# A change to a kernel

A Trainium2 kernel in raw Bass. Each change is traced through the code before it is run; then its result is given, and at the end why.

## The inputs

From the reference program:

~~~python
D_MODEL = 1024
BATCH = 1
SEQ = 512
DEPTH = 1
D_MIX = D_MODEL
D_A = D_MIX // 2
D_B = D_MIX - D_A
CHUNK = 128
H_A = 4
HD_A = D_A // H_A
H_B = 4
HD_B = D_B // H_B
CONV_W = 31
D_FF = 4 * D_MODEL
IN_COLS = 2 * D_A + 2 * D_B
EPS = 1e-6
HEAD_DIM = 64
DSA_HEADS = 8
DIFF_HEADS = 4
DIFF_DIM = 64
IDX_HEADS = 8
IDX_DIM = 64
TOPK_MAX = 256
D_FF_2 = 4 * D_MODEL
ROPE_THETA = 10000.0
Q_BLOCK = 128
NEG = -1e30
DSA_W = DSA_HEADS * HEAD_DIM
DIFF_W = DIFF_HEADS * 2 * DIFF_DIM
MIX_W = DSA_W + DIFF_W
IN_SIZES = (DSA_W, DSA_W, DSA_W,
            IDX_HEADS * IDX_DIM, IDX_DIM, IDX_HEADS,
            DIFF_W, DIFF_W, DIFF_W)
IN_COLS_2 = int(sum(IN_SIZES))
SPLIT_POINTS = tuple(int(v) for v in np.cumsum(IN_SIZES)[:-1])
f32 = jnp.float32
_drawn_inputs = setup_inputs
def setup_inputs(seed=0):
    out = dict(first_inputs(seed))
    for name, value in second_inputs(seed + 1).items():
        if name != "x":
            out[name + "_2"] = value
    return out
def setup_inputs(seed=0):
    import zlib
    import numpy as np
    out = dict(_drawn_inputs(seed))
    spreads = {}
    factors = {'sgu_ln_g': 9.54,
     'sgu_ln_b': 23.607,
     'conv_ln_b': 3.391,
     'g_post_mix_2': 3.989,
     'g_pre_mlp_2': 12.617,
     'g_post_mlp_2': 45.136,
     'g_diff_sub_2': 12.129,
     'lambda_q1_2': 43.528,
     'lambda_k1_2': 200.0,
     'lambda_q2_2': 2.781,
     'sgu_b': 3.059}
    for name, (base, spread) in spreads.items():
        noise = np.random.default_rng([zlib.crc32(name.encode()), seed]).standard_normal(out[name].shape)
        drawn = base * np.exp(spread * noise) if base else spread * noise
        out[name] = __import__('jax').numpy.asarray(drawn.astype(out[name].dtype))
    for name, factor in factors.items():
        out[name] = (out[name] * factor).astype(out[name].dtype)
    return out
~~~

## The kernel

This version passes the check below. Parts that the changes do not touch are left out, as marked.

~~~python
from contextlib import ExitStack
import math
import numpy as np
import concourse.bass as bass
from concourse import mybir
F32 = mybir.dt.float32
F32R = mybir.dt.float32r
ALU = mybir.AluOpType
ACT = mybir.ActivationFunctionType
P = 128
D = 1024
S = 512
KT = D // P
TB = S // P
FF = 4 * D
FT = FF // P
FH = FT // 2
TAPS = 31
PAD = TAPS - 1
POOL_TAPS = 10
# ... lines 21 to 24 left out
EPS = 1e-6
NEG = -1e30
TAKEN = -3e38
LAM_INIT = 0.8 - 0.6 * math.exp(0.0)
IDX_SCALE = (8 ** -0.5) * (64 ** -0.5)
# ... lines 30 to 36 stand in the diff
C_OUT1 = C_U + 4
C_FF1 = C_OUT1 + 8
C_IDXK = C_FF1 + 4 * FH
# ... lines 40 to 46 left out
C_FF2 = C_OUT2 + 8
CHUNKS = C_FF2 + 4 * FH
E_V, E_U, E_OUT1 = 8, 12, 16
E_FF1 = E_OUT1 + 16
# ... lines 51 to 55 left out
E_FF2 = E_OUT2 + 16
# ... lines 57 to 63 left out
PIECES = {20: 2, 21: 2, 24: 2, 27: 2, 30: 2, 31: 2, 32: 2}
# ... lines 65 to 75 left out
def pieces_at(n):
    if n < min(PIECES):
        return range(0)
    first = sum(PIECES.get(m, 3) for m in range(min(PIECES), n))
# ... lines 80 to 88 left out
    return n + 1 if n < DIFF_TILES else DIFF_TILES + 2 * (n - DIFF_TILES + 1)
def turns_of(n):
    return range(1 if n < DIFF_TILES else 2)
# ... lines 92 to 98 stand in the diff
NCOLS = _at
ROW_BS, ROW_LAM = 0, S
NROWS = S + 4 * HD
def build(nc, a):
    ctx = ExitStack()
    with ctx:
        place = [nc.sbuf_base + (-nc.sbuf_base) % 64]
        def size(shape):
            return 4 * int(np.prod(shape[1:]))
        def at(name, shape, dt, offset):
            return nc.alloc_sbuf_tensor_at(name, shape, dt, offset=offset)
        def sb(name, shape, dt=F32):
            offset = place[0]
            place[0] += size(shape) + (-size(shape)) % 32
            return at(name, shape, dt, offset)
# ... lines 114 to 120 stand in the diff
        wl = [sb(f"wl{i}", [P, 1024], F32R) for i in range(SLOTS)]
        uh_at = place[0]
        uh = sb("uh", [P, FH, S], F32R)
        ul_at = place[0]
        ul = sb("ul", [P, FH, S], F32R)
        ident = sb("ident", [P, P])
# ... lines 127 to 129 left out
        inv = sb("inv", [P, 2])
        eps = sb("eps", [P, TB])
        cols = sb("cols", [P, NCOLS])
        rb = sb("rb", [P, S])
# ... lines 134 to 139 stand in the diff
        tmp = [sb(f"tmp{i}", [P, S]) for i in range(4)]
        tmb = [sb(f"tmb{i}", [P, S]) for i in range(4)]
        ss2 = tmp[2]
        rb2 = ss
# ... lines 144 to 152 left out
        behind = place[0]
# ... lines 154 to 168 left out
        qa = at("qa", [P, 4, S], F32, uh_at + 24576)
        va = at("va", [P, TB, 512], F32, ul_at)
        vd = at("vd", [P, TB, 512], F32, ul_at + 8192)
# ... lines 172 to 178 stand in the diff
        sinr = at("sinr", [P, S], F32, behind + 12288)
        probs5 = at("probs5", [P, S], F32, behind + 8192)
        probs6 = at("probs6", [P, S], F32, behind + 14336)
        probs = [probs4[:, i] for i in range(4)] + [probs5[:], probs6[:]]
        pT = [[tmp[3], vd[:, 0]], [tmb[2], vd[:, 1]]]
        turn_bank = [3, 0]
# ... lines 185 to 192 stand in the diff
        sq_bank = [bank[6], bank[3]]
# ... lines 194 to 202 stand in the diff
            sem("cols_loaded"), sem("rows_loaded"), sem("sguw_loaded"), sem("tables_loaded"))
        raw_loaded = [sem(f"raw_loaded{i}") for i in range(SLOTS)]
        high_ready, split_ready, chunk_done = sem("high_ready"), sem("split_ready"), sem("chunk_done")
        slot_open = sem("slot_open")
        half_high, half_split = sem("half_high"), sem("half_split")
        consts_ready, table_loaded, sguw_masked = sem("consts_ready"), sem("table_loaded"), sem("sguw_masked")
        sums_done, sd_ready, rn_ready, bc_done, bc_used = (
            sem("sums_done"), sem("sd_ready"), sem("rn_ready"), sem("bc_done"), sem("bc_used"))
        xh_ready, xl_ready, sq_ready, sq_added = sem("xh_ready"), sem("xl_ready"), sem("sq_ready"), sem("sq_added")
        xg_ready, x1_ready, part_done, conv_pool = sem("xg_ready"), sem("x1_ready"), sem("part_done"), sem("conv_pool")
        x1_kept, tap_ready, first_even_done = sem("x1_kept"), sem("tap_ready"), sem("first_even_done")
        evacuated, down_out = sem("evacuated"), sem("down_out")
        dve_chain = sem("dve_chain")
# ... lines 216 to 222 left out
        mixa_high, mixa_low, mixb_high, mixb_low = (
            sem("mixa_high"), sem("mixa_low"), sem("mixb_high"), sem("mixb_low"))
        square_ready, uh_ready, ul_ready = sem("square_ready"), sem("uh_ready"), sem("ul_ready")
        natural_done, even_out_done = sem("natural_done"), sem("even_out_done")
        gain_ready, second_mean, lam_dots, x3_ready = (
            sem("gain_ready"), sem("second_mean"), sem("lam_dots"), sem("x3_ready"))
        tables_scaled, rope_step, rope_ready = sem("tables_scaled"), sem("rope_step"), sem("rope_ready")
        rope_moved = [sem("rope_moved_even"), sem("rope_moved_odd")]
        ki_ready, ki_moved, wi_transposed, wnat_ready = (
            sem("ki_ready"), sem("ki_moved"), sem("wi_transposed"), sem("wnat_ready"))
        logit_done, relu_out, score_step, top_step = (
            sem("logit_done"), sem("relu_out"), sem("score_step"), sem("top_step"))
        scores_done, shifted, exp_done, probs_ready, turned, pT_ready, pv_done, o_kept = (
# ... lines 236 to 246 stand in the diff
        @block.sync
        def _(sp):
            stream = a["wstream"]
            for k in range(KT):
                if k == 0:
                    sp.dma_start(raw[0][:, 0:512], stream[0][:, 0:512]).then_inc(half_loaded, 16)
                sp.dma_start(x[:, k], a["xT"][k]).then_inc(x_loaded[k], 16)
                if k == 3:
                    sp.dma_start(raw[0][:, 512:], stream[0][:, 512:]).then_inc(raw_loaded[0], 16)
                if k == 4:
                    sp.dma_start(raw[1][:], stream[1]).then_inc(raw_loaded[1], 16)
            for c in (2, 3):
                sp.dma_start(raw[c][:], stream[c]).then_inc(raw_loaded[c], 16)
# ... lines 260 to 268 left out
            def move_rope(g, dst, m):
                sp.wait_ge(rope_ready, g + 1)
                if g == 7:
                    sp.wait_ge(logit_done, 24)
# ... lines 273 to 281 left out
                if n in MOVES_AFTER:
                    g = MOVES_AFTER[n]
                    move_rope(g, (qa, ka)[g % 2], (g - 6) // 2)
# ... lines 285 to 305 stand in the diff
            nc.gpsimd.memset(mask[:], 0.0).then_inc(consts_ready, 1)
            nc.gpsimd.memset(center[:], -1.0 / P).then_inc(consts_ready, 1)
            pool.wait_ge(consts_ready, 3)
# ... lines 309 to 315 left out
            nc.gpsimd.memset(inv[:, 0:1], 1.0 / D).then_inc(consts_ready, 1)
            nc.gpsimd.memset(inv[:, 1:2], 1.0 / P).then_inc(consts_ready, 1)
# ... lines 318 to 416 left out
            for n in range(second_round * SLOTS, second_round * SLOTS + SLOTS):
                split_chunk(n)
                if n == C_FF2 + 3:
                    x4_squares()
# ... lines 421 to 433 stand in the diff
            def three(out, wh_, wl_, mh, ml, start, stop):
                mm(out, wh_, mh, start=start, stop=False)
                mm(out, wh_, ml, start=False, stop=False)
                return mm(out, wl_, mh, start=False, stop=stop)
            def chunk_transposed(s, out, mh, ml, operand=None, tiles0=0, start=True, stop=True, hooks={},
                                 tokens=slice(0, S)):
                for k in range(8):
                    if operand is not None:
                        pe.wait_ge(operand[0], operand[1] + k + 1)
                    ks = slice(k * P, k * P + P)
                    last = three(out, wh[s][:, ks], wl[s][:, ks], mh[:, tiles0 + k, tokens], ml[:, tiles0 + k, tokens],
                                 start and k == 0, stop and k == 7)
                    if k in hooks:
                        hooks[k]()
                last.then_inc(chunk_done, 1)
            def group_natural(n0, b0, before, between=()):
                for j in range(4):
                    s = (n0 + j) % SLOTS
                    pe.wait_ge(split_ready, n0 + j + 1)
                    for t in range(TB):
                        out = bank[(b0 + t) % 4][:]
                        ts = slice(t * P, t * P + P)
                        if j == 0:
                            pe.wait_ge(evacuated, before + t + 1)
                        for kk in range(2):
                            k = 2 * j + kk
                            ws = slice(kk * 512, kk * 512 + 512)
# ... lines 461 to 468 left out
            def several(n0, banks, tiles0, between=None, evacuated_before=None, lag=0):
                for turn in range(8 + lag * (len(banks) - 1)):
                    for c, b in enumerate(banks):
# ... lines 472 to 475 left out
                        ks = slice(k * P, k * P + P)
# ... lines 477 to 496 left out
            def norm_sums(i, src, which, ready, count, src2=None):
                if i >= 1:
                    pe.wait_ge(bc_used, i)
                pe.wait_ge(ready, count)
                for t in range(TB):
                    last = mm(NB[:, t:t + 1], src[:, t * P:t * P + P], inv[:, which:which + 1],
                              start=True, stop=True)
                if src2 is not None:
                    for t in range(TB):
                        last = mm(NB[:, 4 + t:5 + t], src2[:, t * P:t * P + P], inv[:, which:which + 1],
                                  start=True, stop=True)
                last.then_inc(sums_done, 1)
            def head_sums(h):
                at = 4 * (h % 2)
# ... lines 511 to 536 left out
            def norm_spread(i):
                pe.wait_ge(rn_ready, i + 1)
                r = rn1[:] if i == 6 else rn[:, 4:8] if i in (9, 11) else rn[:, 0:4]
                spread(NB, r).then_inc(bc_done, 1)
# ... lines 541 to 589 left out
            def out1_first(o):
# ... lines 591 to 597 left out
                for k in range(4):
                    pe.wait_ge(mixa_high, k + 1)
                    ws = slice(k * 256 + o % 2 * P, k * 256 + o % 2 * P + P)
                    mm(bank[o % 4][:], wh[n % SLOTS][:, ws], uh[:, k], start=k == 0, stop=False)
                    mm(bank[o % 4][:], wl[n % SLOTS][:, ws], uh[:, k], start=False, stop=False)
                for k in range(4):
                    pe.wait_ge(mixa_low, k + 1)
                    ws = slice(k * 256 + o % 2 * P, k * 256 + o % 2 * P + P)
                    last = mm(bank[o % 4][:], wh[n % SLOTS][:, ws], ul[:, k], start=False, stop=k == 3)
                last.then_inc(chunk_done if o % 2 else first_even_done, 1)
            def out1_heads(o, ks):
                for k in ks:
# ... lines 610 to 615 left out
                    ws = slice(i * P, i * P + P)
# ... lines 617 to 622 left out
            def out1_last(o):
                n = C_OUT1 + 7
                if o == 0:
                    pe.wait_ge(split_ready, n + 1)
                    pe.wait_ge(mixb_low, 4)
                if o == 3:
                    pe.wait_ge(evacuated, E_OUT1 + 2 * KT)
                if o >= 4:
                    pe.wait_ge(xl_ready, KT + o - 3)
                ws = slice(o * P, o * P + P)
                last = three(bank[X1_BANKS[o % 4]][:], wh[n % SLOTS][:, ws], wl[n % SLOTS][:, ws], uh[:, 7], ul[:, 7],
                             True, True)
                last.then_inc(chunk_done if o == 7 else part_done, 1)
# ... lines 636 to 653 left out
            norm_spread(4)
            for o in range(4, 8):
# ... lines 656 to 679 stand in the diff
                            chunk_transposed((up0 + c) % SLOTS, bank[c][:], xh, xl)
                    dn0 = up0 + FH
# ... lines 682 to 701 stand in the diff
                    pe.wait_ge(down_out, 16)
                else:
# ... lines 704 to 761 left out
            def turn(n):
# ... lines 763 to 800 left out
            def out2_part(o, k, slot, out):
                pe.wait_ge(xl_ready, 3 * KT + (k + 4) % 8 + 1)
                ws = slice(k % 4 * 256 + o % 2 * P, k % 4 * 256 + o % 2 * P + P)
# ... lines 804 to 819 left out
            def project_part(c, k0, k1):
# ... lines 821 to 824 left out
                for k in range(k0, k1):
                    ks = slice(k * P, k * P + P)
# ... lines 827 to 853 left out
            def out2(m, ks):
# ... lines 855 to 860 left out
                for o in (2 * m, 2 * m + 1):
# ... lines 862 to 865 left out
                    if ks[-1] == 3:
                        last.then_inc(chunk_done if o % 2 else even_out_done, 1)
# ... lines 868 to 872 left out
            out2(3, range(4))
            pe.wait_ge(evacuated, E_OUT2 + 8 + 5)
# ... lines 875 to 936 stand in the diff
            act.dma_start(cols[:, 0:8], a["cols"][:, 0:8]).then_inc(gain1_loaded, 16)
            act.dma_start(cols[:, 8:], a["cols"][:, 8:]).then_inc(cols_loaded, 16)
            act.wait_ge(consts_ready, 11)
            A(soft[:, 0:1], eps[:, 0:1], ACT.Sqrt).then_inc(table_loaded, 1)
            def norm_sd(i):
                act.wait_ge(sums_done, i + 1 if i < 7 else i)
                A(sd[:, 0:TB], NB[:, 0:TB], ACT.Sqrt, bias=eps[:, 0:1]).then_inc(sd_ready, 1)
            def norm_sd_last(i):
                act.wait_ge(sums_done, i)
                A(sd[:, 0:TB], NB[:].rearrange("p (a b) -> p a b", a=TB)[:, :, 0], ACT.Sqrt).then_inc(sd_ready, 1)
            def norm_rb(i, out):
                act.wait_ge(bc_done, i + 1)
                A(out[:], NB[:], ACT.Copy).then_inc(bc_used, 1)
            squares = [0]
            def square(src, scale=1.0):
                i = squares[0]
                if i >= 2:
                    act.wait_ge(sq_added, i - 1)
                A(sq[i % 2][:], src, ACT.Square, scale=scale).then_inc(sq_ready, 1)
                squares[0] += 1
# ... lines 957 to 1046 left out
            def hidden(e0, u0):
                for h in range(2):
                    with act.Fori(0, FH // 4) as r:
                        for c in range(4):
                            act.wait_ge(evacuated, r * 4 + (e0 + h * FH + c + 1))
                            if u0 or h:
                                act.wait_ge(ul_ready, r * 4 + (u0 + h * FH + c - 3))
                            A(tmb[c][:], tmp[c][:], ACT.Square).then_inc(square_ready, 1)
                            A(uh[:, bass.ds(r * 4 + c, 1), :].rearrange("p a n -> p (a n)"), tmp[c][:], ACT.Square
                              ).then_inc(uh_ready, 1)
# ... lines 1057 to 1115 left out
            def exp(n):
                diff, h, tb = tile_of(n)
                N = (tb + 1) * P
                for e in range(2):
# ... lines 1120 to 1122 left out
                    A(probs[slot][:, 0:N], probs[slot][:, 0:N], ACT.Exp, scale=-1.0, bias=soft[:, slot:slot + 1],
                      accum_out=total).then_inc(exp_done, 1)
# ... lines 1125 to 1190 left out
            def keep_x4(k):
                act.wait_ge(xl_ready, 4 * KT + k + 1)
                A(x[:, k], x4_bank[k % 3][:], ACT.Copy).then_inc(x4_kept, 1)
            for k in range(KT):
                act.wait_ge(x4_ready, k + 1)
                A(xh[:, k], x4_bank[k % 3][:], ACT.Copy, scale=col("pre_mlp", k)).then_inc(xh_ready, 1)
                if k:
                    keep_x4(k - 1)
                    act.wait_ge(x4_kept, k)
                    square(x[:, k - 1])
            keep_x4(KT - 1)
            act.wait_ge(x4_kept, KT)
# ... lines 1203 to 1234 stand in the diff
            chain = [0]
            def link(ins):
                chain[0] += 1
                ins.then_inc(dve_chain, 1)
                dve.wait_ge(dve_chain, chain[0])
            def mul(out, p, q):
                return V.tensor_tensor(out, p, q, ALU.mult)
            squares = [0]
            lows = [0]
            def add_square(acc, first, out=None):
                i = squares[0]
                dve.wait_ge(sq_ready, i + 1)
                if first:
                    V.tensor_copy(acc[:], sq[i % 2][:]).then_inc(sq_added, 1)
                else:
                    dve.wait_ge(sq_added, i)
                    V.tensor_tensor((acc if out is None else out)[:], acc[:], sq[i % 2][:], ALU.add).then_inc(sq_added, 1)
                squares[0] += 1
# ... lines 1253 to 1297 left out
            def conv(taps):
                for i in range(steps[0], steps[0] + taps):
                    j, t = DVE_TAPS[i]
                    first = t - (POOL_TAPS if j == 3 else 0)
# ... lines 1302 to 1305 left out
                    acc = conv_acc[i % 2][:]
# ... lines 1307 to 1311 left out
                        ins = V.tensor_scalar(acc, src, w, col("conv_b", j), ALU.mult, ALU.add)
# ... lines 1313 to 1383 left out
            def out1_last(k):
                if k == 7:
                    dve.wait_ge(chunk_done, C_OUT1 + 8)
                else:
                    dve.wait_ge(part_done, 6 + k + 1)
                if k == 0:
                    dve.wait_ge(evacuated, E_OUT1 + 2 * KT)
                out = x1_bank[k % 4][:]
                V.tensor_tensor(out, out, x[:, k], ALU.add).then_inc(x1_ready, 1)
# ... lines 1393 to 1475 left out
            def x1_square(k):
                i = squares[0]
                dve.wait_ge(sq_ready, i + 1)
                if k == 0:
                    V.tensor_copy(NB[:], sq[i % 2][:]).then_inc(sq_added, 1)
                else:
                    dve.wait_ge(sq_added, i)
                    V.tensor_tensor(NB[:] if k < KT - 1 else ss[:], sq[i % 2][:], NB[:], ALU.add).then_inc(sq_added, 1)
# ... lines 1484 to 1486 left out
            for k in range(KT):
                if k < KT - 2:
                    out1_last(k + 2)
                x1_low(k)
# ... lines 1491 to 1523 stand in the diff
            dve.wait_ge(gain_ready, 1)
            for k in range(KT):
                down_tile(k, C_FF1 + 3 * FH, x, 8)
                low_part(k, x[:, k], fgp[:, k:k + 1])
                if k == 0:
                    dve.wait_ge(uh_ready, 2 * FH)
# ... lines 1530 to 1553 left out
            b0 = bank[0]
# ... lines 1555 to 1563 left out
            def rope_first(g, n, first):
# ... lines 1565 to 1569 left out
                cs = rope_tokens(g)
                mul(tmp[0][:, cs], first[:, cs], cosr[:, cs]).then_inc(rope_step, 1)
                mul(tmb[3][:, cs], first[:, cs], sinr[:, cs]).then_inc(evacuated, 1)
            def rope_second(g, n, second):
                dve.wait_ge(chunk_done, n + 2)
                cs = rope_tokens(g)
                mul(tmp[1][:, cs], second[:, cs], sinr[:, cs]).then_inc(rope_step, 1)
                mul(tmp[2][:, cs], second[:, cs], cosr[:, cs]).then_inc(evacuated, 1)
            def rope_join(g, out0):
# ... lines 1579 to 1581 left out
                cs = rope_tokens(g)
# ... lines 1583 to 1776 left out
                    x4_scale(k + 2)
            squares[0] += KT
# ... lines 1779 to 1838 stand in the diff
    f = {k: np.asarray(v) for k, v in inputs.items()}
    f32 = np.float32
    def columns(v):
        return np.reshape(v, (-1, P)).T
    def tiles(w, n):
        k, m = w.shape
        return w.reshape(k // P, P, m // n, n).transpose(2, 1, 0, 3).reshape(m // n, P, -1)
    def natural(w):
        return w.reshape(4, 2, P, 512).transpose(0, 2, 1, 3).reshape(4, P, 1024)
    def halves(w):
# ... lines 1849 to 1856 stand in the diff
    glu = np.stack([tiles(val, P), tiles(gate, P)], axis=1).reshape(8, P, 1024)
    w2 = f["w_in_2"][0]
    at = np.cumsum([0, 512, 512, 512, 512, 64, 8, 512, 512, 512])
    q_a, k_a, v_a, q_i, k_i, w_i, q_d, k_d, v_d = (w2[:, at[i]:at[i + 1]] for i in range(9))
    idxk = np.concatenate([k_i, w_i, np.zeros((D, P - 72), f32)], axis=1)
# ... lines 1862 to 1875 stand in the diff
    freq = (f32(1.0) / np.power(f32(10000.0), np.arange(0, HD, 2, dtype=f32) / f32(HD))).astype(f32)
    angle = (np.arange(S, dtype=f32)[:, None] * freq[None, :]).T
    arrays = {
        "xT": f["x"][0].T.reshape(KT, P, S),
# ... lines 1880 to 1885 stand in the diff
    }
    arrays = {n: np.ascontiguousarray(v) for n, v in arrays.items()}
    assert arrays["wstream"].shape[0] == CHUNKS and arrays["cols"].shape == (P, NCOLS)
# ... lines 1889 to 1895 stand in the diff
~~~

## The check

Each version is built for the chip and then run in the instruction-level simulator with its race detector on. The run must end, and the outputs must be finite and agree with the reference within bounds. A version can fail by a data race, a semaphore race, a deadlock, NaN or inf, wrong values, a read of memory that it has not written, or a refusal by the build. The simulator fills memory that was never written with NaN and refuses most reads of bytes that still belong to an earlier tile.

## Change 1, to the kernel above

~~~diff
--- before.py
+++ after.py
@@ -30,7 +30,6 @@
 ATT_SCALE = 64 ** -0.5
 SLOTS = 4
 WARM_MIDDLE = 3
-POOL_TILES = 2
 C_GLU = 0
 C_V = C_GLU + 8
 C_U = C_V + 4
@@ -92,7 +91,7 @@
 COLS = {}
 _at = 0
 for _name, _n in (("norm1", 8), ("norm2", 8), ("final", 8), ("pre_mix", 8), ("post_mix", 8),
-                  ("pre_mlp", 8), ("post_mlp", 8), ("conv_b", 4), ("conv_g", 4), ("conv_lb", 4),
+                  ("pre_mlp", 8), ("conv_b", 4), ("conv_g", 4), ("conv_lb", 4),
                   ("diff_g", 1), ("sgu_g", 4), ("sgu_lb", 4), ("conv_w", 4 * TAPS)):
     COLS[_name] = _at
     _at += _n
@@ -114,7 +113,9 @@
         def sem(name):
             return ctx.enter_context(nc.semaphore(name))
         x = sb("x", [P, KT, S])
+        xh_at = place[0]
         xh = sb("xh", [P, KT, S], F32R)
+        xl_at = place[0]
         xl = sb("xl", [P, KT, S], F32R)
         raw = [sb(f"raw{i}", [P, 1024]) for i in range(SLOTS)]
         wh = [sb(f"wh{i}", [P, 1024], F32R) for i in range(SLOTS)]
@@ -134,6 +135,9 @@
         ss = sb("ss", [P, S])
         sq = [sb(f"sq{i}", [P, S]) for i in range(2)]
         sd = sb("sd", [P, 8])
+        row_squares = sb("row_squares", [P, 8])
+        row_bias = sb("row_bias", [P, TB])
+        row_factor = sb("row_factor", [P, 8])
         rn = sb("rn", [P, 8])
         rn1 = sb("rn1", [P, TB])
         fgp = sb("fgp", [P, KT])
@@ -172,7 +176,11 @@
         ropey = at("ropey", [P, 2, 2, S], F32, ul_at + 16384)
         probs4 = at("probs4", [P, 4, S], F32, ul_at + 24576)
         ym = at("ym", [P, KT, S], F32, uh_at + 8192)
-        y = at("y", [P, KT, S], F32, behind)
+        y0 = at("y0", [P, TB, 512], F32, behind)
+        post = at("post", [P, D], F32, behind + 8192)
+        x4b = at("x4b", [P, 4, TB, KT, 32], F32, xh_at)
+        x4r = at("x4r", [P, TB, KT, 4, 32], F32, xl_at)
+        x4rows = x4r[:].rearrange("p t k b j -> p t (k b j)")
         work = at("work", [P, TB, S], F32, behind)
         ki = at("ki", [P, S], F32, behind + 8192)
         cosr = at("cosr", [P, S], F32, behind + 10240)
@@ -185,8 +193,6 @@
         relus = [sq[0], sq[1], tmb[2], tmp[3]]
         kept = [tmb[0], tmb[1], rb, vd[:, 2]]
         assert behind + 16384 <= nc.sbuf_usable_end, (behind + 16384, nc.sbuf_usable_end)
-        H = S // 2
-        token_half = [slice(0, H), slice(H, S)]
         bank = [ctx.enter_context(nc.psum_tensor(f"bank{i}", [P, S], F32)) for i in range(8)]
         NB = bank[7]
         xg_bank = [bank[4], bank[5]]
@@ -194,9 +200,6 @@
         conv_acc = [bank[5], bank[6]]
         x1_bank = [bank[i] for i in X1_BANKS]
         x4_bank = [bank[4], bank[5], bank[6]]
-        last_bank = [bank[5], bank[6]]
-        half_bank = [bank[7], bank[3]]
-        product_bank = [bank[0], bank[1], bank[4]]
         x_loaded = [sem(f"x_loaded{k}") for k in range(KT)]
         half_loaded, gain1_loaded = sem("half_loaded"), sem("gain1_loaded")
         cols_loaded, rows_loaded, sguw_loaded, tables_loaded = (
@@ -236,11 +239,14 @@
             sem("scores_done"), sem("shifted"), sem("exp_done"), sem("probs_ready"), sem("turned"),
             sem("pT_ready"), sem("pv_done"), sem("o_kept"))
         lam_exp, eps_scaled = sem("lam_exp"), sem("eps_scaled")
-        ym_gained, y_scaled, y_gained, x4_ready, x4_kept = (
-            sem("ym_gained"), sem("y_scaled"), sem("y_gained"), sem("x4_ready"), sem("x4_kept"))
-        scaled_result, result, pool_result, stored, last_spread = (
-            sem("scaled_result"), sem("result"), sem("pool_result"), sem("stored"), sem("last_spread"))
-        half_done, half_added, half_square = sem("half_done"), sem("half_added"), sem("half_square")
+        ym_gained, y_scaled, x4_ready, x4_kept = (
+            sem("ym_gained"), sem("y_scaled"), sem("x4_ready"), sem("x4_kept"))
+        post_loaded, x4_turned, x4_moved, rows_done = (
+            sem("post_loaded"), sem("x4_turned"), sem("x4_moved"), sem("rows_done"))
+        first_squares, first_bias, first_gained, last_squares, last_root, last_factor, last_gained, first_scaled = (
+            sem("first_squares"), sem("first_bias"), sem("first_gained"), sem("last_squares"), sem("last_root"),
+            sem("last_factor"), sem("last_gained"), sem("first_scaled"))
+        result, pool_result, stored = sem("result"), sem("pool_result"), sem("stored")
         def col(name, k, n=1):
             return cols[:, COLS[name] + k:COLS[name] + k + n]
         block = ctx.enter_context(nc.Block())
@@ -285,21 +291,18 @@
             load_rounds(moving + 3, CHUNKS // SLOTS)
             for n in range(CHUNKS // SLOTS * SLOTS, CHUNKS):
                 load(n)
-            vector_tiles = KT - POOL_TILES
-            def store(k, i):
-                cs = token_half[i]
-                sp.dma_start(a["out"][k][:, cs], x[:, k, cs]).then_inc(stored, 16)
-            for k in range(KT):
-                sp.wait_ge(result, k + 1)
-                store(k, 0)
-            for k in range(vector_tiles):
-                sp.wait_ge(result, KT + k + 1)
-                store(k, 1)
-                if k % 3 == 2:
-                    j = k // 3
-                    sp.wait_ge(pool_result, 2 * j + 2)
-                    store(vector_tiles + j, 1)
-            sp.wait_ge(stored, 16 * 2 * KT)
+            def store(t, d):
+                ds = slice(512 * d, 512 * d + 512)
+                sp.dma_start(a["out"][t][:, ds], x4rows[:, t, ds]).then_inc(stored, 16)
+            for t in range(TB):
+                sp.wait_ge(result, t + 1)
+                store(t, 1)
+                if t:
+                    sp.wait_ge(pool_result, t)
+                    store(t - 1, 0)
+            sp.wait_ge(result, TB + 1)
+            store(TB - 1, 0)
+            sp.wait_ge(stored, 16 * 2 * TB)
         @block.gpsimd
         def _(pool):
             nc.gpsimd.memset(ident[:], 0.0).then_inc(consts_ready, 1)
@@ -421,13 +424,10 @@
             split_rounds(second_round + 1, CHUNKS // SLOTS)
             for n in range(CHUNKS // SLOTS * SLOTS, CHUNKS):
                 split_chunk(n)
-            pool.wait_ge(bc_used, 15)
-            for j in range(POOL_TILES):
-                k = KT - POOL_TILES + j
-                cs = token_half[1]
-                nc.gpsimd.tensor_tensor(y[:, k, cs], y[:, k, cs], rb[:, cs], ALU.mult).then_inc(pool_result, 1)
-                pool.wait_ge(pool_result, 2 * j + 1)
-                nc.gpsimd.tensor_tensor(x[:, k, cs], x[:, k, cs], y[:, k, cs], ALU.add).then_inc(pool_result, 1)
+            for t in range(TB - 1):
+                pool.wait_ge(first_scaled, t + 1)
+                nc.gpsimd.tensor_tensor(x4rows[:, t, 0:512], x4rows[:, t, 0:512], y0[:, t], ALU.add
+                                        ).then_inc(pool_result, 1)
         @block.tensor
         def _(pe):
             mm = nc.tensor.matmul
@@ -656,24 +656,21 @@
                 out1_heads(o, range(3))
             for o in range(4):
                 out1_last(o)
-            def feed_forward(c0, e0, down0, xl0, ul0, i, squares, together, between=None):
+            def feed_first(c0, e0, xl0, i, squares, together, between=None):
+                several(c0, range(together), xl0, between, evacuated_before=e0 - 4)
+                sums_at, spread_at = (0, 2) if i == 5 else (2, 4)
+                norms = {sums_at: lambda: norm_sums(i, ss, 0, sq_added, squares),
+                         spread_at: lambda: norm_spread(i)}
+                for c in range(together, 4):
+                    pe.wait_ge(split_ready, c0 + c + 1)
+                    pe.wait_ge(evacuated, e0 + c - 3)
+                    if c == 3 and i == 5:
+                        pe.wait_ge(xl_ready, xl0 + KT)
+                    chunk_transposed((c0 + c) % SLOTS, bank[c][:], xh, xl, hooks=norms if c == together else {})
+            def feed_forward(c0, e0, ul0):
                 for h in range(2):
                     up0 = c0 + 2 * FH * h
-                    first = 0
-                    if h == 0:
-                        first = 1
-                        several(up0, range(together), xl0, between, evacuated_before=e0 - 4)
-                        sums_at, spread_at = (0, 2) if i == 5 else (2, 4)
-                        norms = {sums_at: lambda: norm_sums(i, ss, 0, sq_added, squares),
-                                 spread_at: lambda: norm_spread(i)}
-                        for c in range(together, 4):
-                            pe.wait_ge(split_ready, up0 + c + 1)
-                            pe.wait_ge(evacuated, e0 + c - 3)
-                            if c == 3 and i == 5:
-                                pe.wait_ge(xl_ready, xl0 + KT)
-                            chunk_transposed((up0 + c) % SLOTS, bank[c][:], xh, xl,
-                                             hooks=norms if c == together else {})
-                    with pe.Fori(first, FH // 4) as r:
+                    with pe.Fori(1 - h, FH // 4) as r:
                         for c in range(4):
                             pe.wait_ge(split_ready, r * 4 + (up0 + c + 1))
                             pe.wait_ge(evacuated, r * 4 + (e0 + h * FH + c - 3))
@@ -682,20 +679,21 @@
                     for c in range(4):
                         o, kk = divmod(c, 2)
                         pe.wait_ge(split_ready, dn0 + c + 1)
-                        if kk == 0 and down0 + 8 * h:
-                            pe.wait_ge(down_out, down0 + 8 * h + o - 1)
+                        if kk == 0 and h:
+                            pe.wait_ge(down_out, 8 * h + o - 1)
                         chunk_transposed((dn0 + c) % SLOTS, bank[4 + o][:], uh, ul, tiles0=8 * kk,
                                          operand=(ul_ready, ul0 + h * FH + 8 * kk) if o == 0 else None,
                                          start=kk == 0, stop=kk == 1)
-                    with pe.Fori(1, 3 if down0 and h else 4) as r:
+                    with pe.Fori(1, 4) as r:
                         for c in range(4):
                             o, kk = divmod(c, 2)
                             pe.wait_ge(split_ready, r * 4 + (dn0 + c + 1))
                             if kk == 0:
-                                pe.wait_ge(down_out, r * 2 + (down0 + 8 * h + o - 1))
+                                pe.wait_ge(down_out, r * 2 + (8 * h + o - 1))
                             chunk_transposed((dn0 + c) % SLOTS, bank[4 + o][:], uh, ul, tiles0=8 * kk,
                                              start=kk == 0, stop=kk == 1)
-            feed_forward(C_FF1, E_FF1, 0, KT, 0, 5, 2 * KT, 3, lambda turn: out1_last(4 + turn) if turn < 4 else None)
+            feed_first(C_FF1, E_FF1, KT, 5, 2 * KT, 3, lambda turn: out1_last(4 + turn) if turn < 4 else None)
+            feed_forward(C_FF1, E_FF1, 0)
             def project(n, u, operand=None, hooks={}, tokens=slice(0, S)):
                 pe.wait_ge(split_ready, n + 1)
                 if n == C_QI + 3:
@@ -875,62 +873,43 @@
             norm_sums_last(12, 5 * KT)
             norm_spread(12)
             keep_warm(WARM_MIDDLE)
-            feed_forward(C_FF2, E_FF2, 16, 4 * KT, 2 * FH, 13, 6 * KT, 3)
-            def half_sums_first(i):
-                if i == 0:
-                    pe.wait_ge(bc_used, 14)
-                    pe.wait_ge(sq_added, 7 * KT - 1)
-                mm(half_bank[i][:, 0:H], ident[:], eps[:, 0:1].to_broadcast([P, H]), start=True, stop=False)
-                for t in range(2):
-                    b = 2 * i + t
-                    mm(half_bank[i][:, t * P:t * P + P], ss[:, b * P:b * P + P], inv[:, 0:1].to_broadcast([P, P]),
-                       start=False, stop=False)
-            def half_sums_last(i):
-                pe.wait_ge(half_square, i + 1)
-                for t in range(2):
-                    b = 2 * i + t
-                    last = mm(half_bank[i][:, t * P:t * P + P], sq[1][:, b * P:b * P + P],
-                              inv[:, 0:1].to_broadcast([P, P]), start=False, stop=t == 1)
-                last.then_inc(sums_done, 1)
-            def half_spread(out, i):
-                for t in range(2):
-                    factor = rn[:, 2 * i + t:2 * i + t + 1].to_broadcast([P, P])
-                    last = nc.tensor.transpose(out[:, t * P:t * P + P], factor, ident[:])
-                return last
-            dn0 = CHUNKS - 4
-            for c in range(2):
-                pe.wait_ge(split_ready, dn0 + c + 1)
-                if c == 0:
-                    pe.wait_ge(down_out, 16 + 8 + 5)
-                chunk_transposed((dn0 + c) % SLOTS, bank[4][:], uh, ul, tiles0=8 * c, start=c == 0, stop=c == 1)
-            for i in range(2):
-                cs = token_half[i]
-                for c in range(2):
-                    n = dn0 + 2 + c
-                    if i == 0:
-                        pe.wait_ge(split_ready, n + 1)
-                        if c == 0:
-                            pe.wait_ge(down_out, 16 + 8 + 6)
-                    for k in range(8):
-                        ks = slice(k * P, k * P + P)
-                        last = three(last_bank[i][:, 0:H], wh[n % SLOTS][:, ks], wl[n % SLOTS][:, ks],
-                                     uh[:, 8 * c + k, cs], ul[:, 8 * c + k, cs], c == 0 and k == 0, c == 1 and k == 7)
-                        if k == 7 and i == 1:
-                            last.then_inc(chunk_done, 1)
-                        if k == 7 and c == 1 and i == 0:
-                            last.then_inc(half_done, 1)
-                        if i == 1 and c == 0 and k == 0:
-                            half_sums_first(0)
-                        if i == 1 and c == 0 and k == 3:
-                            half_sums_last(0)
-                        if i == 1 and c == 0 and k == 6:
-                            pe.wait_ge(rn_ready, 15)
-                            half_spread(half_bank[0], 0).then_inc(bc_done, 1)
-            half_sums_first(1)
-            half_sums_last(1)
-            pe.wait_ge(rn_ready, 16)
-            half_spread(half_bank[1], 1).then_inc(bc_done, 1)
-            half_spread(bank[2], 1).then_inc(last_spread, 1)
+            def rows_group(n0, h, d):
+                for j in range(8):
+                    n = n0 + j
+                    s = n % SLOTS
+                    pe.wait_ge(split_ready, n + 1)
+                    for t in range(TB):
+                        ts = slice(t * P, t * P + P)
+                        out = bank[t if d else 4 + t][:]
+                        if j == 0 and h == 0 and d == 0 and t == 0:
+                            pe.wait_ge(x4_kept, KT)
+                            pe.wait_ge(bc_used, 14)
+                        if j == 0 and h != d:
+                            pe.wait_ge(evacuated, E_FF2 + h * FH + FH - 3 + t)
+                        for kk in range(2):
+                            f = 2 * j + kk
+                            ws = slice(kk * 512, kk * 512 + 512)
+                            if d == 0 and t == 0:
+                                pe.wait_ge(ul_ready, 2 * FH + h * FH + f + 1)
+                            mm(out, uh[:, f, ts], wh[s][:, ws], start=f == 0 and not (d == 1 and h == 1), stop=False)
+                            mm(out, uh[:, f, ts], wl[s][:, ws], start=False, stop=False)
+                            last = mm(out, ul[:, f, ts], wh[s][:, ws], start=False, stop=f == 15 and (h == 1 or d == 0))
+                        if j == 7 and t < 3 and (h or not d):
+                            last.then_inc(rows_done, 1)
+                    last.then_inc(chunk_done, 1)
+            for h in range(2):
+                up0 = C_FF2 + 2 * FH * h
+                if h == 0:
+                    feed_first(C_FF2, E_FF2, 4 * KT, 13, 6 * KT, 3)
+                else:
+                    pe.wait_ge(down_out, 16 + TB)
+                with pe.Fori(1 - h, FH // 4) as r:
+                    for c in range(4):
+                        pe.wait_ge(split_ready, r * 4 + (up0 + c + 1))
+                        pe.wait_ge(evacuated, r * 4 + (E_FF2 + h * FH + c - 3))
+                        chunk_transposed((up0 + c) % SLOTS, bank[4 * h + c][:], xh, xl)
+                for d in range(2):
+                    rows_group(up0 + FH + 8 * d, h, d)
         @block.scalar
         def _(act):
             A = nc.scalar.activation
@@ -1203,32 +1182,36 @@
             square(x[:, KT - 1])
             norm_sd(13)
             norm_rb(13, rb)
+            act.dma_start(post[:], a["post"].partition_broadcast(P)).then_inc(post_loaded, 16)
             hidden(E_FF2, 2 * FH)
-            for k in range(KT - 1):
-                act.wait_ge(down_out, 24 + k + 1)
-                square(y[:, k])
-                A(y[:, k], y[:, k], ACT.Copy, scale=col("post_mlp", k)).then_inc(y_gained, 1)
-            def half_sq(i):
-                cs = token_half[i]
-                act.wait_ge(half_added, i + 1)
-                if i == 0:
-                    act.wait_ge(sq_added, 7 * KT - 2)
-                A(sq[1][:, cs], y[:, KT - 1, cs], ACT.Square).then_inc(half_square, 1)
-            def half_sd(i):
-                act.wait_ge(sums_done, 14 + i)
-                A(sd[:, 2 * i:2 * i + 2], half_bank[i][:, 0:H].rearrange("p (a b) -> p a b", a=2)[:, :, 0], ACT.Sqrt
-                  ).then_inc(sd_ready, 1)
-            def half_gain(i):
-                cs = token_half[i]
-                A(y[:, KT - 1, cs], y[:, KT - 1, cs], ACT.Copy, scale=col("post_mlp", KT - 1)).then_inc(y_gained, 1)
-            half_sq(0)
-            half_gain(0)
-            half_sd(0)
-            half_sq(1)
-            half_sd(1)
-            half_gain(1)
-            act.wait_ge(last_spread, 1)
-            A(rb[:, H:], bank[2][:, 0:H], ACT.Copy).then_inc(bc_used, 1)
+            def move_x4(b, c):
+                act.dma_start(x4r[32 * c:32 * c + 32, :, :, b], x4b[32 * b:32 * b + 32, c]
+                              ).then_inc(x4_moved, 16)
+            act.wait_ge(x4_turned, KT)
+            for i in range(16):
+                act.wait_ge(chunk_done, C_FF2 + 3 * FH + i // 2 + 1)
+                move_x4(i // 4, i % 4)
+            for t in range(TB):
+                act.wait_ge(down_out, 16 + TB + t + 1)
+                A(tmp[t][:], y0[:, t], ACT.Square, accum_out=row_squares[:, t:t + 1]).then_inc(first_squares, 1)
+            def last_rows(t):
+                if t < 3:
+                    act.wait_ge(rows_done, 6 + t + 1)
+                else:
+                    act.wait_ge(chunk_done, CHUNKS)
+                A(tmb[t][:], bank[t][:], ACT.Square, accum_out=row_squares[:, 4 + t:5 + t]).then_inc(last_squares, 1)
+                act.wait_ge(last_squares, t + 1)
+                act.wait_ge(first_bias, 1)
+                A(sd[:, t:t + 1], row_squares[:, 4 + t:5 + t], ACT.Sqrt, scale=1.0 / D, bias=row_bias[:, t:t + 1]
+                  ).then_inc(last_root, 1)
+            def first_rows(t):
+                act.wait_ge(last_factor, t + 1)
+                act.wait_ge(first_gained, t + 1)
+                A(y0[:, t], y0[:, t], ACT.Copy, scale=row_factor[:, t:t + 1]).then_inc(first_scaled, 1)
+            last_rows(0)
+            for t in range(1, TB):
+                last_rows(t)
+                first_rows(t - 1)
         @block.vector
         def _(dve):
             V = nc.vector
@@ -1491,33 +1474,30 @@
                 x1_square(k)
             norm_factor(5)
             dve.wait_ge(bc_used, 6)
-            def hidden(h, e0, u0, up0):
+            def hidden(h, e0, u0, up0, b0=0):
                 with dve.Fori(0, FH // 4) as r:
                     for c in range(4):
                         dve.wait_ge(chunk_done, r * 4 + (up0 + c + 1))
                         if u0 or h:
                             dve.wait_ge(uh_ready, r * 4 + (u0 + h * FH + c - 3))
-                        V.scalar_tensor_tensor(out=tmp[c][:], in0=bank[c][:], scalar=0.0, in1=rb[:], op0=ALU.max,
+                        V.scalar_tensor_tensor(out=tmp[c][:], in0=bank[b0 + c][:], scalar=0.0, in1=rb[:], op0=ALU.max,
                                                op1=ALU.mult).then_inc(evacuated, 1)
                         dve.wait_ge(uh_ready, r * 4 + (u0 + h * FH + c + 1))
                         V.tensor_tensor(ul[:, bass.ds(r * 4 + c, 1), :].rearrange("p a n -> p (a n)"), tmb[c][:],
                                         uh[:, bass.ds(r * 4 + c, 1), :].rearrange("p a n -> p (a n)").bitcast(F32),
                                         ALU.subtract).then_inc(ul_ready, 1)
-            def down_loop(dn0, acc, add):
+            def down_loop(dn0, acc):
                 with dve.Fori(0, 4) as r:
                     for o in range(2):
                         dve.wait_ge(chunk_done, r * 4 + (dn0 + 2 * o + 2))
                         dst = acc[:, bass.ds(r * 2 + o, 1), :].rearrange("p a n -> p (a n)")
-                        if add:
-                            V.tensor_tensor(dst, bank[4 + o][:], dst, ALU.add).then_inc(down_out, 1)
-                        else:
-                            V.tensor_copy(dst, bank[4 + o][:]).then_inc(down_out, 1)
+                        V.tensor_tensor(dst, bank[4 + o][:], dst, ALU.add).then_inc(down_out, 1)
             def down_tile(k, dn0, acc, done0):
                 dve.wait_ge(chunk_done, dn0 + 2 * k + 2)
                 dve.wait_ge(down_out, done0)
                 V.tensor_tensor(acc[:, k], bank[4 + k % 2][:], acc[:, k], ALU.add).then_inc(down_out, 1)
             hidden(0, E_FF1, 0, C_FF1)
-            down_loop(C_FF1 + FH, x, True)
+            down_loop(C_FF1 + FH, x)
             hidden(1, E_FF1, 0, C_FF1 + 2 * FH)
             link(V.tensor_scalar(diff_gain[:], col("diff_g", 0), 1.0 - LAM_INIT, None, ALU.mult))
             mul(fgp[:], col("final", 0, 8), col("pre_mix", 0, 8)).then_inc(gain_ready, 1)
@@ -1779,60 +1759,39 @@
             norm_factor(13)
             dve.wait_ge(bc_used, 14)
             hidden(0, E_FF2, 2 * FH, C_FF2)
-            down_loop(C_FF2 + FH, y, False)
-            hidden(1, E_FF2, 2 * FH, C_FF2 + 2 * FH)
-            for k in range(KT - 1):
-                down_tile(k, C_FF2 + 3 * FH, y, 24)
-                if k > 0:
-                    add_square(ss, k == 1)
-            add_square(ss, False)
-            def last_tile(i):
-                cs = token_half[i]
-                if i == 0:
-                    dve.wait_ge(half_done, 1)
-                else:
-                    dve.wait_ge(chunk_done, CHUNKS)
-                V.tensor_tensor(y[:, KT - 1, cs], last_bank[i][:, 0:H], y[:, KT - 1, cs], ALU.add).then_inc(half_added, 1)
-            def half_factor(i):
-                dve.wait_ge(sd_ready, 13 + i)
-                if i == 0:
-                    dve.wait_ge(bc_done, 14)
-                V.reciprocal(rn[:, 2 * i:2 * i + 2], sd[:, 2 * i:2 * i + 2]).then_inc(rn_ready, 1)
-            products = [0]
-            def scale_result(k, i):
-                cs = token_half[i]
-                n = products[0]
-                if n >= 3:
-                    dve.wait_ge(result, n - 2)
-                mul(product_bank[n % 3][:, 0:H], y[:, k, cs], half_bank[i][:, 0:H]).then_inc(scaled_result, 1)
-                products[0] += 1
-            results = [0]
-            def add_result(k, i):
-                cs = token_half[i]
-                n = results[0]
-                dve.wait_ge(scaled_result, n + 1)
-                V.tensor_tensor(x[:, k, cs], product_bank[n % 3][:, 0:H], x[:, k, cs], ALU.add).then_inc(result, 1)
-                results[0] += 1
-            last_tile(0)
-            half_factor(0)
-            dve.wait_ge(bc_done, 15)
-            dve.wait_ge(y_gained, KT)
-            scale_result(0, 0)
+            def rows_out(n0, done0, t):
+                if t < 3:
+                    dve.wait_ge(rows_done, done0 + t + 1)
+                else:
+                    dve.wait_ge(chunk_done, n0 + 8)
+            for t in range(TB):
+                rows_out(C_FF2 + FH, 0, t)
+                V.tensor_copy(y0[:, t], bank[4 + t][:]).then_inc(down_out, 1)
+            hidden(1, E_FF2, 2 * FH, C_FF2 + 2 * FH, 4)
             for k in range(KT):
-                if k + 1 < KT:
-                    scale_result(k + 1, 0)
-                add_result(k, 0)
-                if k == 4:
-                    last_tile(1)
-                if k == 6:
-                    half_factor(1)
-            dve.wait_ge(bc_done, 16)
-            dve.wait_ge(y_gained, KT + 1)
-            scale_result(0, 1)
-            for k in range(KT - POOL_TILES):
-                if k + 1 < KT - POOL_TILES:
-                    scale_result(k + 1, 1)
-                add_result(k, 1)
+                V.transpose(x4b[:, :, :, k].rearrange("p c t j -> p t c j"),
+                            x[:, k].rearrange("p (t c j) -> p t c j", t=TB, c=4)).then_inc(x4_turned, 1)
+            for t in range(TB):
+                rows_out(C_FF2 + 3 * FH, 3, t)
+                dve.wait_ge(down_out, 16 + t + 1)
+                V.tensor_tensor(y0[:, t], bank[4 + t][:], y0[:, t], ALU.add).then_inc(down_out, 1)
+            dve.wait_ge(post_loaded, 16)
+            dve.wait_ge(first_squares, TB)
+            V.tensor_scalar(row_bias[:], row_squares[:, 0:TB], 1.0 / D, EPS, ALU.mult, ALU.add).then_inc(first_bias, 1)
+            for t in range(TB):
+                mul(y0[:, t], y0[:, t], post[:, 0:512]).then_inc(first_gained, 1)
+            dve.wait_ge(x4_moved, 16 * 16)
+            for t in range(TB):
+                dve.wait_ge(last_squares, t + 1)
+                mul(bank[t][:], bank[t][:], post[:, 512:]).then_inc(last_gained, 1)
+                dve.wait_ge(last_root, t + 1)
+                V.reciprocal(row_factor[:, t:t + 1], sd[:, t:t + 1]).then_inc(last_factor, 1)
+                dve.wait_ge(last_gained, t + 1)
+                dve.wait_ge(last_factor, t + 1)
+                V.scalar_tensor_tensor(out=x4rows[:, t, 512:], in0=bank[t][:], scalar=row_factor[:, t:t + 1],
+                                       in1=x4rows[:, t, 512:], op0=ALU.mult, op1=ALU.add).then_inc(result, 1)
+            V.scalar_tensor_tensor(out=x4rows[:, 3, 0:512], in0=y0[:, 3], scalar=row_factor[:, 3:4],
+                                   in1=x4rows[:, 3, 0:512], op0=ALU.mult, op1=ALU.add).then_inc(result, 1)
 def kernel(**inputs):
     import concourse.bacc as bacc
     from concourse.bass_utils import run_bass_kernel_spmd
@@ -1849,8 +1808,10 @@
         return w.reshape(D, 2, 4, 2, 32).transpose(0, 1, 3, 2, 4).reshape(D, 512)
     def down(w):
         return w.reshape(2, 2, 8, P, 8, P).transpose(0, 4, 1, 3, 2, 5).reshape(2, 16, P, 1024)
-    def feed_forward(w_up, w_down):
-        up, dn = tiles(w_up, P).reshape(2, FH, P, 1024), down(w_down)
+    def down_rows(w):
+        return w.reshape(2, 8, 2, P, 2, 512).transpose(0, 4, 1, 3, 2, 5).reshape(2, 16, P, 1024)
+    def feed_forward(w_up, w_down, lay):
+        up, dn = tiles(w_up, P).reshape(2, FH, P, 1024), lay(w_down)
         return [up[0], dn[0], up[1], dn[1]]
     w_in, w_out = f["w_in"][0], f["w_out"][0]
     u, v, val, gate = (w_in[:, 512 * i:512 * i + 512] for i in range(4))
@@ -1862,14 +1823,14 @@
     parts = [glu, natural(v), tiles(u, P), tiles(w_out[:512], 256),
              w_out[512:896].reshape(3, P, 8, P).transpose(2, 0, 1, 3).reshape(3, 8, P, P).transpose(0, 2, 1, 3).reshape(3, P, -1),
              w_out[896:].reshape(1, P, -1),
-             *feed_forward(f["w_ff1"][0], f["w_ff2"][0]),
+             *feed_forward(f["w_ff1"][0], f["w_ff2"][0], down),
              tiles(idxk, P), tiles(halves(q_i), P), tiles(halves(q_d), P), tiles(halves(k_d), P), natural(v_d),
              natural(v_a),
              *(tiles(halves(w), P)[2 * m:2 * m + 2] for m in range(2) for w in (q_a, k_a)),
              tiles(f["w_out_2"][0][512:], 256), tiles(f["w_out_2"][0][:512], 256),
-             *feed_forward(f["w_up_2"][0], f["w_down_2"][0])]
+             *feed_forward(f["w_up_2"][0], f["w_down_2"][0], down_rows)]
     cols = [f["norm1_g"], f["norm2_g"], f["final_g"], f["g_pre_mix_2"], f["g_post_mix_2"], f["g_pre_mlp_2"],
-            f["g_post_mlp_2"], f["conv_b"], f["conv_ln_g"], f["conv_ln_b"], f["g_diff_sub_2"], f["sgu_ln_g"], f["sgu_ln_b"]]
+            f["conv_b"], f["conv_ln_g"], f["conv_ln_b"], f["g_diff_sub_2"], f["sgu_ln_g"], f["sgu_ln_b"]]
     taps = f["conv_w"][0].reshape(TAPS, 4, P).transpose(2, 1, 0).reshape(P, 4 * TAPS)
     rows = [f["sgu_b"], f["lambda_q1_2"], f["lambda_k1_2"], f["lambda_q2_2"],
             f["lambda_k2_2"]]
@@ -1880,6 +1841,7 @@
         "wstream": np.concatenate(parts, axis=0),
         "cols": np.concatenate([columns(c) for c in cols] + [taps], axis=1),
         "rows": np.concatenate([r.reshape(-1) for r in rows]),
+        "post": f["g_post_mlp_2"].reshape(-1),
         "sguw": f["sgu_w"][0].transpose(2, 0, 1),
         "cos": np.tile(np.cos(angle), (4, 1)),
         "sin": np.tile(np.sin(angle), (4, 1)),
@@ -1889,7 +1851,7 @@
     nc = bacc.Bacc("TRN2", target_bir_lowering=False, num_devices=1)
     a = {n: nc.dram_tensor(n, v.shape, mybir.dt.from_np(v.dtype), kind="ExternalInput").ap()
          for n, v in arrays.items()}
-    a["out"] = nc.dram_tensor("out", (KT, P, S), F32, kind="ExternalOutput").ap()
+    a["out"] = nc.dram_tensor("out", (TB, P, D), F32, kind="ExternalOutput").ap()
     build(nc, a)
     r = run_bass_kernel_spmd(nc, [arrays], core_ids=[0])
-    return np.ascontiguousarray(np.asarray(r.results[0]["out"]).reshape(D, S).T).reshape(1, S, D)
+    return np.ascontiguousarray(np.asarray(r.results[0]["out"])).reshape(1, S, D)
~~~

### Trace

1. The hunks, in order.
- Constants, `COLS`: `POOL_TILES` and the eight `post_mlp` columns go.
- SBUF: `xh_at`/`xl_at`; small `row_squares`, `row_bias`, `row_factor`; `y` gives way to `y0` and `post` at `behind`; `x4b` overlays `xh`, `x4r` overlays `xl`.
- PSUM names for the half-token ending go. New semaphores come.
- SP: eight stores of [128, 512] gated by `result`/`pool_result`.
- Pool: three adds gated by `first_scaled`.
- PE: `feed_first`/`feed_forward` split; new `rows_group`.
- ACT: `post` DMA, 16 `move_x4` DMAs, row squares, roots, scaling.
- DVE: `hidden` gains `b0`; row evacuation, block transposes, final rows.
- Host: `down_rows`, `post`, output [4, 128, 1024].

2. Space. The three new tiles take 32 + 32 + 32 = 96 bytes. `cols` shrinks from 201 to 193 columns: 804 bytes padded to 832 becomes 772 padded to 800. Net growth is 64 bytes. The `behind` region needs 8192 + 4096, within the old 16384. Other allocations are left out, so the exact total cannot be formed.

3. First feed-forward. The old `first` was 1 for h=0 and 0 for h=1; `Fori(1 - h, 4)` matches. The old down loop had `down0` = 0, hence bound 4 and waits `8*h + o - 1` for h=1; unchanged. DVE produces 8 + 8 = 16 on `down_out`.

4. Weight layout. `down_rows` gives axes h, d, j, p, kk, n. PE reads `wh[s][:, kk*512:...]` with `uh[:, 2j+kk, ts]`; row h*2048 + (2j+kk)*128 + p agrees. Stationary is 128 wide, moving 512 wide, output one 2 KiB bank.

5. Banks and start flags. h=0 up projections use banks 0–3, d=0 uses 4–7, d=1 uses 0–3; h=1 up uses 4–7, d=0 uses 4–7, d=1 continues in 0–3. Does anything clear the d=1 partial sum between halves? A `first_mm` clears only its own bank, and every h=1 start lands in banks 4–7. For d=1, h=1, `start` is false throughout, so the sum continues.

6. Bank hand-over. h=0,d=0 waits `x4_kept` KT (banks 4–6) and `bc_used` 14 (bank 7, read by `norm_rb(13)`). h=0,d=1 for t waits `E_FF2 + 13 + t`, exactly the last evacuation of bank t. h=1 up waits `down_out, 20`, DVE's four copies. In its loop, r=1,c=0 waits E_FF2+17, the first evacuation of bank 4. r=3,c=3 waits E_FF2+28, the r=2 evacuation of bank 7. h=1,d=0 waits E_FF2+29+t, again the exact one. No second engine meets PE in a bank.

7. Counts. `rows_done` rises 3 for (0,0), 3 for (1,0), 3 for (1,1): readers use 1–3, 4–6, 7–9. For t=3 the waits are C_FF2+FH+8, C_FF2+3FH+8 and CHUNKS; each chunk increments `chunk_done` once at t=3. TensorE matmuls complete in program order, so these counts name the right matmul. `down_out` is 20 after copies, 24 after adds; ACT waits 21–24.

8. Hidden data. At t=0,d=0 PE waits `ul_ready` 2FH + h*FH + f + 1; DVE's `ul` write follows `uh_ready`, so both are present. ACT overwrites `uh` for h=1 only after an evacuation that follows an h=1 up chunk, hence after all h=0 row matmuls.

9. Is `xh` still being read when `x4b` is written? DVE's last `hidden(1)` wait is C_FF2+32+16 = C_FF2+3FH, the last up chunk. `x4r` is written by DMAs after `x4_turned` and a later `chunk_done`. Both overlays are 4·4·8·32·4 = 16384 bytes. Free.

10. Transpose geometry. A 32×32 block transpose leaves token t*128+32c+i, feature k*128+32b+j at partition 32b+i, `[c][t][k][j]`. `move_x4` carries `x4b[32b:32b+32, c]` to `x4r[32c:32c+32, :, :, b]`, giving partition 32c+i and column k*128+32b+j. Correct. Partitions move through dim 0 only. The operands are float32 with three free dims; the Trainium skill gives 32×32 blocks for the Vector engine but does not say which pattern ranks or dtypes are accepted. With j=32 innermost, each block is one run. This stays a small risk of refusal.

11. `x4_moved` is shared by sixteen DMAs, but its only wait is 256, the full total, so no partial count is trusted. `x` is final: `keep_x4` preceded the squares behind norm 13.

12. `post` is loaded over `ki`/`cosr` bytes after `norm_rb(13)`, which follows attention and output projection through the norm chain. DVE waits `post_loaded` 16. Old users in left-out lines cannot be inspected, nor can any left-out use of `y`.

13. Row statistics. ACT squares `y0[:, t]` into `tmp[t]` after `down_out`, later than all DVE writes there. DVE forms `row_bias` = s/D + EPS after `first_squares` 4, then gains `y0`, so squares precede the gain. For the second half ACT squares bank t, DVE multiplies it only after `last_squares` t+1. Sqrt with scale 1/D and bias gives the whole RMS; ACT waits both `last_squares` and `first_bias`. The scratch `tmb[t]` was read by DVE before `ul_ready`, which PE awaited before `rows_done`.

14. Same-engine reads. The final DVE instruction reads `y0[:, 3]`, whose gain nobody on DVE awaits by `first_gained`. Is it stale? VectorE is strict FIFO, and DVE has since waited on `last_gained` 1–4, completions of later DVE operations; the hazard described for adjacent operations does not reach across them. `row_factor` and bank t have exact waits.

15. Cycles. ACT at `last_rows(0)` needs `first_bias`, which needs the earlier ACT squares and the `post` DMA that ACT issued before. `first_rows(0)` comes after `last_rows(1)` and needs `last_factor` 1, which needs `last_root` 1. DVE t=1 needs `last_squares` 2, already issued. `x4_turned` needs `hidden(1)`, which ACT has served. No loop.

16. Ending. Pool's adds follow `first_scaled`, itself after `last_factor` and so after DVE's `x4_moved` wait. Its halves are disjoint from DVE's 512: columns. SP: `result` 1–4, `pool_result` 1–3, then `result` 5; eight stores give 128 = 16·2·4. Host `cols` drops the same vector as `COLS`; the output reshapes straight to [1, 512, 1024].

17. Weighing. No fault follows from the printed lines. The riskiest new access is the overlay of `x4b` on `xh`, closed by DVE's wait `chunk_done` C_FF2+3FH. Residual doubt lies in the multi-dimensional transpose operand and the unseen space total. The forecast is a pass.

Verdict before the run: it passes the check (chance of passing: 80 in 100).

### Result

The version passed the check. It also gave the right result on a Trainium2 chip.

## Why change 1 passed

A near version read memory that it had not written, or went out of bounds:

~~~text
RuntimeError: Attempt to read data for sbuf tensor x4rows_125 (id: 82) accessed memory that's potentially conflicting with
  - x4r_124 (line 108, 
~~~

From that version to this one:

~~~diff
--- before.py
+++ after.py
@@ -181,5 +181,5 @@
         x4b = at("x4b", [P, 4, TB, KT, 32], F32, xh_at)
         x4r = at("x4r", [P, TB, KT, 4, 32], F32, xl_at)
-        x4rows = at("x4rows", [P, TB, D], F32, xl_at)
+        x4rows = x4r[:].rearrange("p t k b j -> p t (k b j)")
         work = at("work", [P, TB, S], F32, behind)
         ki = at("ki", [P, S], F32, behind + 8192)
~~~

The easiest place to break is the name under which the final rows are read. The sixteen `move_x4` DMAs write the bytes at `xl_at` through `x4r`. Pool, DVE and the SP stores then read them as `x4rows`. Here `x4rows = x4r[:].rearrange("p t k b j -> p t (k b j)")` is a view of that same tensor, so every read names the tensor that the DMAs wrote. `dve.wait_ge(x4_moved, 16 * 16)` orders the data: 16 DMAs times 16 is 256, the full total.

The near version differs only in allocating `x4rows` separately at `xl_at`. Layout, size and waits were the same: 4·8·4·32 and 4·1024 both give 4096 floats per partition. The DMAs wrote nothing under that second name; the only writes to it are the results of the Pool and DVE operations that first read it as an input. The message names exactly this pair: a read of `x4rows_125` is potentially conflicting with `x4r_124`.

The deciding rule comes from the message together with the check's statement that most reads of bytes still belonging to an earlier tile are refused. Overlays as such are allowed: `x4b` on `xh` and `x4r` on `xl` are written under their new names before being read, after `hidden(1)` has seen the last up-projection chunk.

By the code, the refused alias names the same bytes in the same order. Its behaviour on a chip was not run.

The trace in hindsight. The forecast was right. Steps 9, 10 and 11 carried it: `xh` and `xl` are free after chunk C_FF2+3FH, the block move lands on partition 32c+i and column k*128+32b+j, and the wait of 256 covers all sixteen DMAs. Step 9 checked when the overlaid bytes are free, but no step asked whether `x4rows` reads bytes under the name that wrote them, so the near version's risk was passed over. The result settles two open doubts: the space total in step 2 and the transpose operand in step 10. Steps 2 and 12 rested on left-out lines for other allocations and for old users of the `behind` region.

To carry over. When a change overlays a buffer and uses it in two shapes, check that the reading name is a view of the tensor that was written, not a second allocation at the same offset that nothing has written before the read.
